# HGRN head-pair pipeline: finer Pool semaphores, reordered weight splits on ScalarE and VectorE, earlier output-projection matmuls on TensorE

A Trainium2 kernel in raw Bass, reviewed for correctness before it was run.

## The reference

~~~python
import math
import jax, jax.numpy as jnp
from jax import lax
import numpy as np
D_MODEL = 1024
BATCH = 1
SEQ = 256
DEPTH = 2
N_A_LAYERS = DEPTH // 2
N_B_LAYERS = DEPTH - N_A_LAYERS
EPS = 1e-6
D_FF = 2816
FFN_RES = 0.5
HGRN_HEADS = 8
HGRN_EXPAND = 128
HGRN_F_DIM = HGRN_HEADS * HGRN_EXPAND
HGRN_V_HEAD = D_MODEL // HGRN_HEADS
HGRN_CHUNK = 64
HGRN_IN_DIM = 2 * HGRN_F_DIM + 2 * D_MODEL
DIFF_HEADS = 8
DIFF_HEAD_DIM = D_MODEL // (2 * DIFF_HEADS)
DIFF_V_DIM = 2 * DIFF_HEAD_DIM
DIFF_Q_DIM = 2 * DIFF_HEADS * DIFF_HEAD_DIM
DIFF_KV_DIM = 2 * DIFF_HEADS * DIFF_HEAD_DIM + DIFF_HEADS * DIFF_V_DIM
Q_BLOCK = 128
N_BUCKETS = 32
MAX_DISTANCE = 128
kernel_name = "yoco_hgrn2_diffattn_macaron"
def rmsnorm(x, w):
    xf = x.astype(jnp.float32)
    y = xf * lax.rsqrt(jnp.mean(xf * xf, axis=-1, keepdims=True) + EPS)
    return (y * w.astype(jnp.float32)).astype(x.dtype)
def swiglu(x, w_in, w_out):
    g, u = jnp.split(x @ w_in, 2, axis=-1)
    return (jax.nn.silu(g) * u) @ w_out
def to_heads(t, n_heads):
    b, s, _ = t.shape
    return t.reshape(b, s, n_heads, -1).transpose(0, 2, 1, 3)
def chunk_gated_recurrence(q, k, v, logf):
    b_, h_, s_, dk = q.shape
    dv = v.shape[-1]
    c = HGRN_CHUNK
    n = s_ // c
    q = q.reshape(b_, h_, n, c, dk)
    k = k.reshape(b_, h_, n, c, dk)
    v = v.reshape(b_, h_, n, c, dv)
    bcum = jnp.cumsum(logf.reshape(b_, h_, n, c, dk), axis=3)
    b_last = bcum[:, :, :, -1:, :]
    b_mid = bcum[:, :, :, c // 2 - 1:c // 2, :]
    u = jnp.einsum('bhncd,bhnce->bhnde', k * jnp.exp(b_last - bcum), v)
    decay = jnp.exp(b_last[:, :, :, 0, :])
    def step(s, xs):
        dec, un = xs
        return dec[..., None] * s + un, s
    s0 = jnp.zeros((b_, h_, dk, dv), jnp.float32)
    _, s_prev = lax.scan(step, s0, (jnp.moveaxis(decay, 2, 0), jnp.moveaxis(u, 2, 0)))
    s_prev = jnp.moveaxis(s_prev, 0, 2)
    o_inter = jnp.einsum('bhncd,bhnde->bhnce', q * jnp.exp(bcum), s_prev)
    qi = q * jnp.exp(bcum - b_mid)
    ki = k * jnp.exp(b_mid - bcum)
    a = jnp.einsum('bhncd,bhnmd->bhncm', qi, ki)
    mask = jnp.tril(jnp.ones((c, c), dtype=bool))
    a = jnp.where(mask, a, 0.0)
    o_intra = jnp.einsum('bhncm,bhnme->bhnce', a, v)
    return (o_inter + o_intra).reshape(b_, h_, s_, dv)
def hgrn2_mixer(h, w_in, lb, gnorm_w, w_out):
    b_, s_, _ = h.shape
    q, f, i, g = jnp.split(h @ w_in, [HGRN_F_DIM, 2 * HGRN_F_DIM, 2 * HGRN_F_DIM + D_MODEL], axis=-1)
    q = jax.nn.silu(q.astype(jnp.float32))
    f = lb + (1.0 - lb) * jax.nn.sigmoid(f.astype(jnp.float32))
    k = 1.0 - f
    o = chunk_gated_recurrence(to_heads(q, HGRN_HEADS), to_heads(k, HGRN_HEADS),
                               to_heads(i.astype(jnp.float32), HGRN_HEADS),
                               to_heads(jnp.log(f), HGRN_HEADS))
    o = o.transpose(0, 2, 1, 3)
    gate = jax.nn.silu(g.astype(jnp.float32)).reshape(b_, s_, HGRN_HEADS, HGRN_V_HEAD)
    o = rmsnorm(o, gnorm_w) * gate
    return (o.reshape(b_, s_, D_MODEL).astype(h.dtype) @ w_out).astype(h.dtype)
def t5_bucket(rel):
    n = jnp.maximum(rel, 0)
    max_exact = N_BUCKETS // 2
    nf = jnp.maximum(n, 1).astype(jnp.float32)
    large = max_exact + (jnp.log(nf / max_exact) / math.log(MAX_DISTANCE / max_exact)
                         * (N_BUCKETS - max_exact)).astype(jnp.int32)
    large = jnp.minimum(large, N_BUCKETS - 1)
    return jnp.where(n < max_exact, n, large)
def shared_kv(h, kv_norm_w, w_kv):
    kv = rmsnorm(h, kv_norm_w) @ w_kv
    hd = DIFF_HEADS * DIFF_HEAD_DIM
    k1, k2, v = jnp.split(kv, [hd, 2 * hd], axis=-1)
    return (to_heads(k1, DIFF_HEADS), to_heads(k2, DIFF_HEADS), to_heads(v, DIFF_HEADS))
def diff_attention(h, k1, k2, v, w_q, lam_p, subln_w, w_out, rel_bias, lambda_init):
    b_, s_, _ = h.shape
    scale = DIFF_HEAD_DIM ** -0.5
    q1, q2 = jnp.split(h @ w_q, 2, axis=-1)
    nb = s_ // Q_BLOCK
    def blocks(t):
        t = (to_heads(t, DIFF_HEADS) * scale).astype(h.dtype)
        return t.reshape(b_, DIFF_HEADS, nb, Q_BLOCK, DIFF_HEAD_DIM).transpose(2, 0, 1, 3, 4)
    lp = lam_p.astype(jnp.float32)
    lam = jnp.exp(jnp.sum(lp[0] * lp[1])) - jnp.exp(jnp.sum(lp[2] * lp[3])) + lambda_init
    k_pos = jnp.arange(s_, dtype=jnp.int32)
    table = rel_bias.astype(jnp.float32)
    def one_block(args):
        q1c, q2c, blk = args
        q_pos = blk * Q_BLOCK + jnp.arange(Q_BLOCK, dtype=jnp.int32)
        rel = q_pos[:, None] - k_pos[None, :]
        bias = table[t5_bucket(rel)].transpose(2, 0, 1)[None]
        causal = rel >= 0
        def probs(qc, kk):
            sc = jnp.einsum('bhqd,bhkd->bhqk', qc, kk).astype(jnp.float32) + bias
            return jax.nn.softmax(jnp.where(causal, sc, -jnp.inf), axis=-1)
        p = probs(q1c, k1) - lam * probs(q2c, k2)
        return jnp.einsum('bhqk,bhke->bhqe', p.astype(v.dtype), v)
    o = lax.map(one_block, (blocks(q1), blocks(q2), jnp.arange(nb, dtype=jnp.int32)))
    o = o.transpose(1, 0, 3, 2, 4).reshape(b_, s_, DIFF_HEADS, DIFF_V_DIM)
    o = rmsnorm(o, subln_w) * (1.0 - lambda_init)
    return (o.reshape(b_, s_, D_MODEL) @ w_out).astype(h.dtype)
def setup_inputs(seed: int = 0) -> dict:
    key = jax.random.key(seed)
    ks = jax.random.split(key, 16)
    f32 = jnp.float32
    def nrm(k, shape, fan_in):
        return jax.random.normal(k, shape, f32) * fan_in ** -0.5
    def gain(k, shape):
        return 1.0 + 0.02 * jax.random.normal(k, shape, f32)
    return {
        "x": jax.random.normal(ks[0], (BATCH, SEQ, D_MODEL), f32),
        "norm_w": gain(ks[1], (DEPTH, 3, D_MODEL)),
        "ffn_w_in": nrm(ks[2], (DEPTH, 2, D_MODEL, 2 * D_FF), D_MODEL),
        "ffn_w_out": nrm(ks[3], (DEPTH, 2, D_FF, D_MODEL), D_FF),
        "hgrn_w_in": nrm(ks[4], (N_A_LAYERS, D_MODEL, HGRN_IN_DIM), D_MODEL),
        "hgrn_lower_bounds": 0.1 * jax.random.normal(ks[5], (DEPTH, HGRN_F_DIM), f32),
        "hgrn_gnorm_w": gain(ks[6], (N_A_LAYERS, HGRN_V_HEAD)),
        "hgrn_w_out": nrm(ks[7], (N_A_LAYERS, D_MODEL, D_MODEL), D_MODEL),
        "kv_norm_w": gain(ks[8], (D_MODEL,)),
        "w_kv": nrm(ks[9], (D_MODEL, DIFF_KV_DIM), D_MODEL),
        "rel_bias": 0.5 * jax.random.normal(ks[10], (N_BUCKETS, DIFF_HEADS), f32),
        "diff_w_q": nrm(ks[11], (N_B_LAYERS, D_MODEL, DIFF_Q_DIM), D_MODEL),
        "diff_lambda": 0.1 * jax.random.normal(ks[12], (N_B_LAYERS, 4, DIFF_HEAD_DIM), f32),
        "diff_subln_w": gain(ks[13], (N_B_LAYERS, DIFF_V_DIM)),
        "diff_w_out": nrm(ks[14], (N_B_LAYERS, D_MODEL, D_MODEL), D_MODEL),
        "final_norm_w": gain(ks[15], (D_MODEL,)),
    }
def reference(x, norm_w, ffn_w_in, ffn_w_out, hgrn_w_in, hgrn_lower_bounds, hgrn_gnorm_w,
              hgrn_w_out, kv_norm_w, w_kv, rel_bias, diff_w_q, diff_lambda, diff_subln_w,
              diff_w_out, final_norm_w):
    lbs = jnp.cumsum(jax.nn.softmax(hgrn_lower_bounds.astype(jnp.float32), axis=0), axis=0)
    h = x
    k1 = k2 = v = None
    for l in range(DEPTH):
        h = h + FFN_RES * swiglu(rmsnorm(h, norm_w[l, 0]), ffn_w_in[l, 0], ffn_w_out[l, 0])
        hn = rmsnorm(h, norm_w[l, 1])
        if l < N_A_LAYERS:
            h = h + hgrn2_mixer(hn, hgrn_w_in[l], lbs[l], hgrn_gnorm_w[l], hgrn_w_out[l])
        else:
            j = l - N_A_LAYERS
            lambda_init = 0.8 - 0.6 * math.exp(-0.3 * l)
            h = h + diff_attention(hn, k1, k2, v, diff_w_q[j], diff_lambda[j], diff_subln_w[j],
                                   diff_w_out[j], rel_bias, lambda_init)
        h = h + FFN_RES * swiglu(rmsnorm(h, norm_w[l, 2]), ffn_w_in[l, 1], ffn_w_out[l, 1])
        if l == N_A_LAYERS - 1:
            k1, k2, v = shared_kv(h, kv_norm_w, w_kv)
    return rmsnorm(h, final_norm_w)
_drawn_inputs = setup_inputs
def setup_inputs(seed=0):
    import zlib
    import numpy as np
    out = dict(_drawn_inputs(seed))
    spreads = {}
    factors = {'hgrn_lower_bounds': 6.85,
     'hgrn_gnorm_w': 4.164,
     'kv_norm_w': 4.4,
     'diff_subln_w': 5.939,
     'final_norm_w': 2.862}
    for name, (base, spread) in spreads.items():
        noise = np.random.default_rng([zlib.crc32(name.encode()), seed]).standard_normal(out[name].shape)
        drawn = base * np.exp(spread * noise) if base else spread * noise
        out[name] = __import__('jax').numpy.asarray(drawn.astype(out[name].dtype))
    for name, factor in factors.items():
        out[name] = (out[name] * factor).astype(out[name].dtype)
    return out
~~~

## The kernel before

This version passed the check below.

Parts that the change does not touch are left out, as marked.

~~~python
import math
import concourse.bass as bass
import numpy as np
from concourse import mybir
from concourse.alu_op_type import AluOpType as ALU
F32 = mybir.dt.float32
F32R = mybir.dt.float32r
U32 = mybir.dt.uint32
ACT = mybir.ActivationFunctionType
AX_X = mybir.AxisListType.X
ds = bass.ds
P = 128
EPS = 1e-6
MASKED = -3.0e38
CHUNK = 64
N_BUCKETS = 32
MAX_DISTANCE = 128
RING = 4
LOTS = 8
def shape_constants(T):
    ident = np.eye(P, dtype=np.float32)
    m, c = np.arange(P)[:, None], np.arange(P)[None, :]
# ... lines 23 to 33 left out
def trunk(nc, x, norm_w, ffn_w_in, ffn_w_out, hgrn_w_in, hgrn_lower_bounds, hgrn_gnorm_w,
          hgrn_w_out, kv_norm_w, w_kv, rel_bias, diff_w_q, diff_lambda, diff_subln_w,
          diff_w_out, final_norm_w, c_ident, c_causal, c_resets, c_onehot, out):
    _, T, D = x.shape
    F = ffn_w_out.shape[2]
    H = rel_bias.shape[1]
    KD, KF, TB = D // P, F // P, T // P
    NP_IN = F // 256
    NP_OUT = D // 256
    HP = H // 2
    DH = diff_lambda.shape[2]
    LAMBDA_INIT = 0.8 - 0.6 * math.exp(-0.3 * 1)
    assert T == 256 and D == 1024 and KF == 22 and H == 8 and DH == 64
    WHOLE = [(0, 4), (4, 4)]
    QUARTERS = [(0, [(0, 3), (3, 3)]), (6, [(0, 3), (3, 2)]),
                (11, [(0, 3), (3, 3)]), (17, [(0, 3), (3, 2)])]
    FFN_SLABS = 2 * NP_IN + 4 * NP_OUT
    S_FFN1 = 0
    S_HGRN = S_FFN1 + FFN_SLABS
    S_HOUT = S_HGRN + 4 * HP
    S_FFN2 = S_HOUT + NP_OUT
    S_KV = S_FFN2 + FFN_SLABS
    S_FFN3 = S_KV + 8
    S_DIFF = S_FFN3 + FFN_SLABS
    S_DOUT = S_DIFF + 4
    S_FFN4 = S_DOUT + NP_OUT
    S_END = S_FFN4 + FFN_SLABS
    FFNS = [(S_FFN1, 0), (S_FFN2, 1), (S_FFN3, 2), (S_FFN4, 3)]
    W_NORM = {0: 0, 1: KD, 2: 2 * KD, 3: 3 * KD, 4: 4 * KD, 5: 5 * KD, 6: 7 * KD}
    W_KV = 6 * KD
    W_LB = 8 * KD
    W_GN = 10 * KD
    W_SUB = W_GN + 1
    NCOL = W_SUB + 1
    VECTORS = [(norm_w.rearrange("l s (c p) -> (l s c) p", p=P), 0),
# ... lines 69 to 109 left out
    AX_, AY_ = at_hhi + 4 * KD * T, at_hlo + 4 * KD * T
# ... lines 111 to 124 left out
    kd_rows = scratch("kd_rows", [P, TB, 2, P], at_w + 512 + 3 * B2)
    a_T = scratch("a_T", [P, 2, TB, P], at_w + 512 + 4 * B2)
    state = scratch("state", [P, 2, 3, P], at_w + 512 + 5 * B2)
    fr, fg, kk, lg, bc, dm, dl, e0 = (
        scratch(n, [P, 2, T], at_z + j * B2) for j, n in enumerate(("fr", "fg", "kk", "lg", "bc", "dm", "dl", "e0")))
    e1, e2, e3, qr, sg, qq = (
        scratch(n, [P, 2, T], AX_ + j * B2) for j, n in enumerate(("e1", "e2", "e3", "qr", "sg", "qq")))
    qi, ki, kd, qe = (scratch(n, [P, 2, T], AY_ + j * B2) for j, n in enumerate(("qi", "ki", "kd", "qe")))
    o_sb = scratch("o_sb", [P, TB, 2, P], AY_ + 4 * B2)
    o_sq = scratch("o_sq", [P, TB, 2, P], AY_ + 5 * B2)
    bias = scratch("bias", [P, H, T], at_z)
    q_T = scratch("q_T", [P, 2 * HP, T], at_z + 8192)
    NS = P + T
    sc = scratch("sc", [P, 2, 2, NS], AX_)
    pr = scratch("pr", [P, 2, NS], AX_ + 4 * 4 * NS)
    pa = scratch("pa", [P, NS], AX_ + 6 * 4 * NS)
    p_T = scratch("p_T", [P, 2, NS], AY_)
    y_rows = scratch("y_rows", [P, TB, D], at_z)
    y_w = scratch("y_w", [P, KD, T], at_w)
    banks = [nc.alloc_psum_tensor(f"bank{b}", [P, 512], F32) for b in range(8)]
    bias_dram = nc.dram_tensor("bias_scratch", [H, T + P], F32, kind="Internal")
    bias_wide = nc.dram_tensor("bias_wide", [P, H * (T + P)], F32, kind="Internal")
    def sem(name):
        return nc.alloc_semaphore(name)
    lot_landed = [sem(f"lot_landed{j}") for j in range(LOTS)]
    hi_split, lo_split, slab_used = sem("hi_split"), sem("lo_split"), sem("slab_used")
    x_landed = [sem(f"x_landed{j}") for j in range(2)]
    vec_landed = [sem("vec_landed_sp"), sem("vec_landed_act")]
    ident_landed, hg_landed = sem("ident_landed"), sem("hg_landed")
    tab_landed, lam_landed = sem("tab_landed"), sem("lam_landed")
    ones_set, neg_set, aT_zeroed, brow_set = sem("ones_set"), sem("neg_set"), sem("aT_zeroed"), sem("brow_set")
    x_turned, vec_turned, cols_ready = sem("x_turned"), sem("vec_turned"), sem("cols_ready")
    brow_done, brow_ready, bias_stored, bias_widened, bias_landed = (
        sem("brow_done"), sem("brow_ready"), sem("bias_stored"), sem("bias_widened"), sem("bias_landed"))
    lb_step, lb_exp, lam_dot, lam_exp, lam_step = (
        sem("lb_step"), sem("lb_exp"), sem("lam_dot"), sem("lam_exp"), sem("lam_step"))
    resid_act = sem("resid_act")
    even_done, half_ready, resid_ready = sem("even_done"), sem("half_ready"), sem("resid_ready")
    xh_ready, xl_ready, kxh_ready, kxl_ready = (
        sem("xh_ready"), sem("xl_ready"), sem("kxh_ready"), sem("kxl_ready"))
    sumsq_step, stat_done, ms_ready, rstd_ready, diag_ready, rb_done, rb_ready = (
        sem("sumsq_step"), sem("stat_done"), sem("ms_ready"), sem("rstd_ready"), sem("diag_ready"),
        sem("rb_done"), sem("rb_ready"))
    gate_scaled, silu_ready, hid_ready, hidh_ready, hidl_ready = (
        sem("gate_scaled"), sem("silu_ready"), sem("hid_ready"), sem("hidh_ready"), sem("hidl_ready"))
    fr_ready, fsig_ready, f_ready, lg_ready, bc_ready, d_ready, k_ready = (
        sem("fr_ready"), sem("fsig_ready"), sem("f_ready"), sem("lg_ready"), sem("bc_ready"), sem("d_ready"), sem("k_ready"))
    qr_ready, qsig_ready, q_ready = sem("qr_ready"), sem("qsig_ready"), sem("q_ready")
    e_ready, ki_ready, kqd_ready = sem("e_ready"), sem("ki_ready"), sem("kqd_ready")
    coreA_done, kdr_ready, aT_ready, coreB_done, st_ready = (
        sem("coreA_done"), sem("kdr_ready"), sem("aT_ready"), sem("coreB_done"), sem("st_ready"))
    hv_ready, gsig_ready, hgate_ready = sem("hv_ready"), sem("gsig_ready"), sem("hgate_ready")
    o_done, o_ready, osq_ready, oss_ready, oms_ready, ors_ready, on_step = (
        sem("o_done"), sem("o_ready"), sem("osq_ready"), sem("oss_ready"), sem("oms_ready"), sem("ors_ready"), sem("on_step"))
    oT_done, oh_ready, ol_ready = sem("oT_done"), sem("oh_ready"), sem("ol_ready")
    kv_ready, qT_ready = sem("kv_ready"), sem("qT_ready")
    sc_done, sc_ready, nmx_ready, exp_ready, rcp_ready, rl_ready, pa_ready, pr_ready, pT_done, pT_ready = (
        sem("sc_done"), sem("sc_ready"), sem("nmx_ready"), sem("exp_ready"), sem("rcp_ready"), sem("rl_ready"),
        sem("pa_ready"), sem("pr_ready"), sem("pT_done"), sem("pT_ready"))
    yw_ready, y_turned, y_ready, y_stored = sem("yw_ready"), sem("y_turned"), sem("y_ready"), sem("y_stored")
    def fh(pair):
        return 2 * (pair % 2), 2 * (pair % 2) + 1
    def u_of(head, c):
        j = (c // 2) * 2 + head
        return banks[6 + c % 2][:, j * P:(j + 1) * P]
    def out_bank(m, c):
        return ((0, 1, 2, 3, 5, 6, 4, 7), (0, 1, 2, 3, 4, 6, 5, 7))[m][c]
    def turn_bank(m):
        return banks[(7, 5)[m]]
    block = nc.Block()
    block.__enter__()
    @block.sync
    def _(sp):
        def lot(s, i, b, src):
            m = 2 * s + b
            kc = src.shape[1]
            if m >= LOTS:
                sp.wait_ge(lo_split, m - LOTS + 1 + 8 * i)
            sp.dma_start(raw[:, m % LOTS, 0:kc, :], src).then_inc(lot_landed[m % LOTS], 16)
        def slab(s, i, w, k_first, lots, col):
            for b, (k0, kc) in enumerate(lots):
                lot(s, i, b, w[:, k_first + k0:k_first + k0 + kc, ds(col, 256)])
        def ffn(base, l, j):
            win = ffn_w_in[l, j].rearrange("(k p) n -> p k n", p=P)
            wout = ffn_w_out[l, j].rearrange("(k p) n -> p k n", p=P)
            def pair(s, i, col):
                slab(s, i, win, 0, WHOLE, col)
                slab(s + 1, i, win, 0, WHOLE, col + F)
            start = 0
            if base == 0:
                pair(0, 0, 0)
                slab(2, 0, win, 0, WHOLE, 256)
                sp.dma_start(table[:], rel_bias).then_inc(tab_landed, 16)
                sp.dma_start(onehot[:], c_onehot).then_inc(tab_landed, 16)
                sp.dma_start(lam_rows[:], diff_lambda[0].partition_broadcast(P)).then_inc(lam_landed, 16)
                sp.dma_start(causal[:], c_causal).then_inc(hg_landed, 16)
                sp.dma_start(resets[:], c_resets).then_inc(hg_landed, 16)
# ... lines 222 to 244 left out
        for dp in range(NP_OUT):
            slab(S_HOUT + dp, 0, who, 0, WHOLE, dp * 256)
        ffn(S_FFN2, 0, 1)
        wkv = w_kv.rearrange("(k p) n -> p k n", p=P)
# ... lines 249 to 266 left out
    def _(pe):
# ... lines 268 to 315 left out
        def ffn(base, f, r_in, r_out, stats):
# ... lines 317 to 345 left out
                    pe.wait_ge(hidl_ready, NP_IN * f + (NP_IN if q == 3 else NP_IN - 1))
                    features(s + q, i, lots, b, h_hi, h_lo, k_first=k_first, first=q == 0,
                             last=q == 3, middle=even_done if q == 3 else None)
            out_pair(sb, 0, 0, False)
            out_pair(sb + 4, 0, 2, False)
            out_pair(sb + 8, 0, 4, True)
            out_pair(sb + 12, 0, 6, True)
        def out_part(base, m, dp, g, k0, k1):
            o = banks[out_bank(m, 2 * dp + g)][:, 0:T]
            for k in range(k0, k1):
                if g == 0 and k % 4 == 0:
                    split_wait(base + dp, 0, k // 4)
                if g == 0:
                    pe.wait_ge(ol_ready, HP * m + k // 2 + 1)
                wc = slice(g * P, (g + 1) * P)
                ring = (base + dp) % RING
                ins = three(o, w_hi[:, ring, k, wc], w_lo[:, ring, k, wc], h_hi[:, k, :], h_lo[:, k, :],
                            k == 0, k == KD - 1)
            if k1 == KD:
                ins.then_inc(slab_used if g else even_done, 1)
        def mixer_out(base, m):
            for dp in range(NP_OUT):
                for g in range(2):
                    out_part(base, m, dp, g, KD - 2 if dp < NP_OUT - 1 else 0, KD)
        def turn_out(m, p):
            pe.wait_ge(on_step, (2 * (p + 1) if m == 0 else 2 * HP + p + 1))
            for head in range(2):
                for tb in range(TB):
                    ins = nc.tensor.transpose(turn_bank(m)[:, head * T + tb * P:head * T + (tb + 1) * P],
                                              o_sb[:, tb, head, :], ident[:])
            ins.then_inc(oT_done, 1)
        pe.wait_ge(ident_landed, 16)
        for c in range(KD):
            if c == 2:
                for q in range(2):
                    pe.wait_ge(vec_landed[q], 16 * 3)
                nc.tensor.transpose(banks[0][:, 0:NCOL], vec_rows[0:NCOL, :], ident[0:NCOL, 0:NCOL]).then_inc(vec_turned, 1)
            if c % 4 == 0:
                pe.wait_ge(x_landed[c // 4], 16)
            for tb in range(TB):
                ins = nc.tensor.transpose(banks[4 + c // 2][:, (c % 2) * T + tb * P:(c % 2) * T + (tb + 1) * P],
                                          x_rows[:, tb, c * P:(c + 1) * P], ident[:])
            if c % 2:
                ins.then_inc(x_turned, 1)
        pe.wait_ge(ones_set, 1)
        pe.wait_ge(cols_ready, 1)
        ffn(S_FFN1, 0, 0, 1, True)
        def core_a(i, after=True):
            pe.wait_ge(kqd_ready, i + 1)
            pe.wait_ge(ki_ready, i + 1)
            if after:
                pe.wait_ge(o_ready, i)
            for tb in range(TB):
                for head in range(2):
                    nc.tensor.transpose(banks[4][:, (2 * tb + head) * P:(2 * tb + head + 1) * P],
                                        kd[:, head, tb * P:(tb + 1) * P], ident[:])
            for head in range(2):
                for tb in range(TB):
                    t = slice(tb * P, (tb + 1) * P)
                    ins = mm(banks[5][:, (2 * head + tb) * P:(2 * head + tb + 1) * P], ki[:, head, t],
                             qi[:, head, t], start=True, stop=True)
            ins.then_inc(coreA_done, 1)
        def core_b(i):
            pe.wait_ge(kdr_ready, i + 1)
            pe.wait_ge(hv_ready, i + 1)
            for head in range(2):
                for c in range(3):
                    tok = slice(CHUNK * (c % 2), CHUNK * (c % 2) + CHUNK)
                    ins = mm(u_of(head, c), kd_rows[tok, c // 2, head, :],
                             hv[tok, c // 2, head * P:(head + 1) * P], start=True, stop=True)
            ins.then_inc(coreB_done, 1)
        def core_c(i):
            pe.wait_ge(aT_ready, i + 1)
            pe.wait_ge(st_ready, 6 * (i + 1))
            for tb in range(TB):
                for head in range(2):
                    lo = (2 * tb + head) * P
                    ins = mm(banks[4][:, lo:lo + P], a_T[:, head, tb, :], hv[:, tb, head * P:(head + 1) * P],
                             start=True, stop=tb == 0)
                    for c in (2 * tb, 2 * tb + 1):
                        if c:
                            rows = slice(CHUNK * (c % 2), CHUNK * (c % 2) + CHUNK)
                            ins = mm(banks[4][rows, lo:lo + P], qe[:, head, c * CHUNK:(c + 1) * CHUNK],
                                     state[:, head, c - 1, :], start=False, stop=True, skip_group_check=tb == 0)
            ins.then_inc(o_done, 1)
        features(S_HGRN, 0, WHOLE, two(banks[0]), x_hi, x_lo, act=x_chunk(1))
        stat(1)
        features(S_HGRN + 1, 0, WHOLE, two(banks[1]), x_hi, x_lo)
        spread(1)
        tokens(S_HGRN + 2, 0, banks[2], x_hi, x_lo)
        tokens(S_HGRN + 3, 0, banks[3], x_hi, x_lo)
        pe.wait_ge(fr_ready, 1)
        features(S_HGRN + 4, 0, WHOLE, two(banks[0]), x_hi, x_lo)
        core_a(0, after=False)
        def head_pair(s, i, n, last):
            pe.wait_ge(qr_ready, i + n)
            features(s + 1, i, WHOLE, two(banks[1]), x_hi, x_lo)
            core_b(i + n - 1)
            tokens(s + 2, i, banks[2], x_hi, x_lo)
            core_c(i + n - 1)
            pe.wait_ge(hgate_ready, i + n)
            tokens(s + 3, i, banks[3], x_hi, x_lo)
            if not last:
                pe.wait_ge(fr_ready, i + n + 1)
                features(s + 4, i, WHOLE, two(banks[0]), x_hi, x_lo)
                turn_out(0, i + n - 1)
                core_a(i + n)
        with pe.Fori(0, HP - 2) as i:
            head_pair(S_HGRN + 4, i, 1, False)
        last = HP - 1
        head_pair(S_HGRN + 4 * last, 0, last, True)
        turn_out(0, last - 1)
        pe.wait_ge(qr_ready, HP)
        out_part(S_HOUT, 0, 0, 0, 0, KD - 2)
        core_a(last)
        out_part(S_HOUT, 0, 0, 1, 0, KD - 2)
        core_b(last)
        pe.wait_ge(hgate_ready, HP)
        out_part(S_HOUT, 0, 1, 0, 0, KD - 2)
        core_c(last)
        out_part(S_HOUT, 0, 1, 1, 0, KD - 2)
        for g in range(2):
            out_part(S_HOUT, 0, 2, g, 0, KD - 2)
        turn_out(0, last)
        mixer_out(S_HOUT, 0)
        ffn(S_FFN2, 1, 2, 3, True)
        for j in range(8):
            if j >= 4:
                pe.wait_ge(kv_ready, j - 3)
            if j < 4:
                features(S_KV + j, 0, WHOLE, two(banks[j % 4]), kx_hi, kx_lo,
                         act=(kxl_ready, lambda k: k + 1) if j == 0 else None)
            else:
                tokens(S_KV + j, 0, banks[j % 4], kx_hi, kx_lo)
            if j == 0:
                stat(3)
            if j == 1:
                spread(3)
        pe.wait_ge(kv_ready, 8)
        ffn(S_FFN3, 2, 3, 4, False)
        def scores(h):
            pe.wait_ge(qT_ready, 2 if h < 4 else 4)
            if h >= 2:
                pe.wait_ge(sc_ready, 4 * (h - 1))
            rows = slice(DH * (h % 2), DH * (h % 2) + DH)
            for m in range(2):
                bank = banks[2 * (h % 2) + m]
                n = m * HP + h // 2
                mm(bank[:, 0:P], q_T[rows, n, 0:P], k_T[rows, n, 0:P], start=True, stop=True)
                ins = mm(bank[:, P:NS], q_T[rows, n, P:T], k_T[rows, n, 0:T], start=True, stop=True)
            ins.then_inc(sc_done, 1)
        def turn_probs(h):
            pe.wait_ge(pr_ready, 2 * (h + 1))
            for j in range(3):
                ins = nc.tensor.transpose(banks[4][:, j * P:(j + 1) * P], pr[:, h % 2, j * P:(j + 1) * P], ident[:])
            ins.then_inc(pT_done, 1)
        def values(h):
            pe.wait_ge(pT_ready, h + 1)
            if h >= 4 and h % 2 == 0:
                pe.wait_ge(o_ready, HP + h // 2 - 1)
            bank = banks[6 + (h // 2) % 2]
            vc = slice(h * P, (h + 1) * P)
            o0, o1 = (bank[:, (2 * tb + h % 2) * P:(2 * tb + h % 2 + 1) * P] for tb in range(2))
            mm(o0, p_T[:, h % 2, 0:P], v_all[:, 0, vc], start=True, stop=True)
            mm(o1, p_T[:, h % 2, P:2 * P], v_all[:, 0, vc], start=True, stop=False)
            ins = mm(o1, p_T[:, h % 2, 2 * P:NS], v_all[:, 1, vc], start=False, stop=True)
            if h % 2:
                ins.then_inc(o_done, 1)
        for j in range(4):
            features(S_DIFF + j, 0, WHOLE, two(banks[j]), x_hi, x_lo,
# ... lines 516 to 532 left out
        for dp in range(NP_OUT - 1):
            for g in range(2):
                out_part(S_DOUT, 1, dp, g, 0, KD - 2)
        mixer_out(S_DOUT, 1)
        ffn(S_FFN4, 3, 5, 6, True)
# ... lines 538 to 545 left out
    def _(act):
        A = nc.scalar.activation
# ... lines 548 to 618 left out
        for v, row in VECTORS[1::2]:
            act.dma_start(vec_rows[row:row + v.shape[0], :], v).then_inc(vec_landed[1], 16)
        act.wait_ge(ones_set, 1)
        A(small[:, 61:62], ones[:, 0:1], ACT.Copy)
        act.wait_ge(cols_ready, 1)
        act.wait_ge(resid_ready, 2)
        x_first(0)
        act.wait_ge(resid_ready, 4)
        x_first(1)
        resid_chunks(1)
        split_lot(0, 0, 0, 4)
        act.wait_ge(resid_ready, 8)
        x_first(4)
        x_first(5)
        split_lot(1, 0, 4, 4)
        resid_chunks(3)
        split(1, 0, WHOLE)
        for tb in range(TB):
            ins = A(x_rows[:, tb, :], x_rows[:, tb, :], ACT.Square, accum_out=m_sq[:, tb:tb + 1])
        ins.then_inc(stat_done, 1)
        for s in range(2, 4):
            split(s, 0, WHOLE)
        act.wait_ge(lb_step, 2)
        A(lb_tmp[:, 2:4, :], lb_tmp[:, 0:2, :], ACT.Exp).then_inc(lb_exp, 1)
        act.wait_ge(lam_dot, 1)
        A(lam4[:, 2:4], lam4[:, 0:2], ACT.Exp).then_inc(lam_exp, 1)
        act.wait_ge(brow_ready, 1)
        act.wait_ge(brow_set, 1)
        act.dma_start(bias_dram[:, :], bias_rows[:]).then_inc(bias_stored, 16)
        ffn(S_FFN1, 0, 1)
        act.wait_ge(bias_stored, 16)
        act.dma_start(bias_wide[:, :], bias_dram.ap().rearrange("h r -> (h r)").partition_broadcast(P)
                      ).then_inc(bias_widened, 16)
        def head_pair(s, i, prev, first):
            n = i + (0 if first else prev + 1)
            split(s + 4, i, WHOLE)
            act.wait_ge(fr_ready, n + 1)
            A(fg[:], fr[:], ACT.Sigmoid).then_inc(fsig_ready, 1)
            split(s + 5, i, WHOLE)
            act.wait_ge(qr_ready, n + 1)
            A(sg[:], qr[:], ACT.Sigmoid).then_inc(qsig_ready, 1)
            act.wait_ge(f_ready, n + 1)
            A(lg[:], fg[:], ACT.Ln).then_inc(lg_ready, 1)
            act.wait_ge(d_ready, n + 1)
            A(e2[:], dm[:], ACT.Exp, scale=-1.0).then_inc(e_ready, 1)
            A(e3[:], dl[:], ACT.Exp).then_inc(e_ready, 1)
            A(e1[:], dm[:], ACT.Exp).then_inc(e_ready, 1)
            A(e0[:], bc[:], ACT.Exp).then_inc(e_ready, 1)
            split(s + 6, i, WHOLE)
            if not first:
                o_square(i + prev + 1)
            split(s + 7, i, WHOLE)
            act.wait_ge(slab_used, s + 4 + 4 * i)
            if not first:
                act.wait_ge(on_step, 2 * (i + prev + 1))
            for tb in range(TB):
                ins = A(hgate[:, tb, :], banks[3][:, tb * 256:(tb + 1) * 256], ACT.Sigmoid, scale=r_col[:, tb:tb + 1])
            ins.then_inc(gsig_ready, 1)
            if not first:
                o_high(0, i + prev + 1, i + prev, cols[:, W_GN:W_GN + 1])
        head_pair(S_HGRN, 0, -1, True)
        with act.Fori(0, HP - 1) as i:
            head_pair(S_HGRN + 4, i, 0, False)
        o_square(HP)
        o_high(0, HP, HP - 1, cols[:, W_GN:W_GN + 1])
        mixer_out(S_HOUT, 2)
        ffn(S_FFN2, 1, 3)
        for j in range(8):
            split(S_KV + j + 4, 0, WHOLE)
        ffn(S_FFN3, 2, 4)
        act.wait_ge(bias_widened, 16)
        act.dma_start(bias[:], bass.AP(bias_wide, P - 1, [[H * (T + P) - 1, P], [T + P, H], [1, T]])
                      ).then_inc(bias_landed, 16)
        def exps(h):
            act.wait_ge(nmx_ready, h + 1)
            if h >= 1:
                act.wait_ge(rcp_ready, h)
            for m in range(2):
                for blk, (a, b) in enumerate(((0, P), (P, NS))):
                    j = 2 * m + blk
                    ins = A(sc[:, h % 2, m, a:b], sc[:, h % 2, m, a:b], ACT.Exp, bias=neg_mx[:, j:j + 1],
                            accum_out=p_sum[:, j:j + 1])
            ins.then_inc(exp_ready, 1)
        for j in range(3):
            split(S_DIFF + j + 4, 0, WHOLE)
        exps(0)
        split(S_DIFF + 7, 0, WHOLE)
        for h in range(H):
            if h + 1 < H:
                exps(h + 1)
            act.wait_ge(pT_done, h + 1)
            A(p_T[:, h % 2, :], banks[4][:, 0:NS], ACT.Copy).then_inc(pT_ready, 1)
            if h % 2:
                act.wait_ge(o_done, HP + h // 2 + 1)
                if h >= 3:
                    act.wait_ge(oT_done, HP + h // 2)
                    o_high(1, HP + h // 2, h // 2 - 1, sub_w)
                A(o_sb[:].rearrange("p b h e -> p (b h e)"), banks[6 + (h // 2) % 2][:], ACT.Copy).then_inc(o_ready, 1)
                o_square(HP + h // 2 + 1)
        o_high(1, 2 * HP, HP - 1, sub_w)
# ... lines 719 to 725 left out
    def _(dve):
        V = nc.vector
# ... lines 728 to 901 left out
        def a_evac(n):
            dve.wait_ge(coreA_done, n + 1)
            V.tensor_copy(kd_rows[:].rearrange("p b h e -> p (b h e)"), banks[4][:]).then_inc(kdr_ready, 1)
            V.copy_predicated(a_T[:].rearrange("p h b e -> p (h b) e"),
                              causal[:].bitcast(U32).unsqueeze(1).to_broadcast([P, 4, P]),
                              banks[5][:].rearrange("p (j e) -> p j e", j=4)).then_inc(aT_ready, 1)
        def b_evac(n):
            dve.wait_ge(coreB_done, n + 1)
            for head in range(2):
                V.tensor_copy(state[:, head, 0, :], u_of(head, 0)).then_inc(st_ready, 1)
            for c in (1, 2):
                for head in range(2):
                    dve.wait_ge(st_ready, 6 * n + 2 * c + head - 1)
                    V.scalar_tensor_tensor(state[:, head, c, :], state[:, head, c - 1, :],
                                           e0[:, head, c * CHUNK + CHUNK - 1:c * CHUNK + CHUNK],
                                           u_of(head, c), ALU.mult, ALU.add).then_inc(st_ready, 1)
        def c_evac(n):
            dve.wait_ge(o_done, n + 1)
            V.tensor_copy(o_sb[:].rearrange("p b h e -> p (b h e)"), banks[4][:]).then_inc(o_ready, 1)
        def head_pair(s, i, prev, first):
            n = i + (0 if first else prev + 1)
            pv = None if first else i + prev
            if first:
                ms(1)
                split(s + 4, i, WHOLE)
                diagonal(1)
                rb_copy(1)
                dve.wait_ge(rb_ready, 2)
            dve.wait_ge(slab_used, s + 1 + 4 * i)
            V.tensor_tensor(fr[:], pair_ap(banks[0][:]), bcast(rstd_b), ALU.mult).then_inc(fr_ready, 1)
            if not first:
                split(s + 4, i, WHOLE)
                a_evac(pv)
            dve.wait_ge(slab_used, s + 2 + 4 * i)
            V.tensor_tensor(qr[:], pair_ap(banks[1][:]), bcast(rstd_b), ALU.mult).then_inc(qr_ready, 1)
            split(s + 5, i, WHOLE)
            if not first:
                b_evac(pv)
            dve.wait_ge(fsig_ready, n + 1)
            for head in range(2):
                hc = 2 * n + head
                ins = V.tensor_scalar(fg[:, head, :], fg[:, head, :], small[:, ds(hc + 16, 1)], small[:, ds(hc + 8, 1)],
                                      ALU.mult, ALU.add)
            ins.then_inc(f_ready, 1)
            dve.wait_ge(f_ready, n + 1)
            V.tensor_scalar(kk[:], fg[:], -1.0, 1.0, ALU.mult, ALU.add).then_inc(k_ready, 1)
            dve.wait_ge(lg_ready, n + 1)
            V.tensor_tensor_scan(bc[:].rearrange("p h t -> p (h t)"), resets[:], lg[:].rearrange("p h t -> p (h t)"),
                                 0.0, ALU.mult, ALU.add).then_inc(bc_ready, 1)
            dve.wait_ge(bc_ready, n + 1)
            b3 = by_chunk(bc)
            V.tensor_tensor(by_chunk(dm), b3, b3[:, :, CHUNK // 2 - 1:CHUNK // 2].to_broadcast([P, 8, CHUNK]), ALU.subtract)
            V.tensor_tensor(by_chunk(dl), b3[:, :, CHUNK - 1:CHUNK].to_broadcast([P, 8, CHUNK]), b3, ALU.subtract).then_inc(d_ready, 1)
            split(s + 6, i, WHOLE)
            if not first:
                c_evac(pv)
            dve.wait_ge(slab_used, s + 3 + 4 * i)
            for tb in range(TB):
                ins = V.tensor_scalar(hv[:, tb, :], banks[2][:, tb * 256:(tb + 1) * 256], r_col[:, tb:tb + 1], None, ALU.mult)
            ins.then_inc(hv_ready, 1)
            if not first:
                o_norm(pv + 1, True)
            dve.wait_ge(e_ready, 4 * n + 1)
            dve.wait_ge(k_ready, n + 1)
            V.tensor_tensor(ki[:], kk[:], e2[:], ALU.mult).then_inc(ki_ready, 1)
            if not first:
                o_scale(pv + 1, True, 2 * (pv + 1))
            split(s + 7, i, WHOLE)
            dve.wait_ge(gsig_ready, n + 1)
            for tb in range(TB):
                ins = V.scalar_tensor_tensor(hgate[:, tb, :], banks[3][:, tb * 256:(tb + 1) * 256], r_col[:, tb:tb + 1],
                                             hgate[:, tb, :], ALU.mult, ALU.mult)
            ins.then_inc(hgate_ready, 1)
            if not first:
                o_low(0, pv + 1, pv, cols[:, W_GN:W_GN + 1])
        head_pair(S_HGRN, 0, -1, True)
        with dve.Fori(0, HP - 1) as i:
            head_pair(S_HGRN + 4, i, 0, False)
        last = HP - 1
        a_evac(last)
        b_evac(last)
        c_evac(last)
        o_norm(HP, True)
        dve.wait_ge(hgate_ready, HP)
        o_scale(HP, True, 2 * HP)
        o_low(0, HP, last, cols[:, W_GN:W_GN + 1])
        mixer_out(S_HOUT, 0, 2)
        ffn(S_FFN2, 1, 2, 3, True, 3)
        ms(3)
        split(S_KV + 4, 0, WHOLE)
        diagonal(3)
        rb_copy(3)
        dve.wait_ge(rb_ready, 4)
        for j in range(8):
            dve.wait_ge(slab_used, S_KV + j + 1)
            if j < 4:
                V.tensor_tensor(k_T[:, 2 * j:2 * j + 2, :], pair_ap(banks[j % 4][:]), bcast(rstd_b), ALU.mult).then_inc(kv_ready, 1)
            else:
                for tb in range(TB):
                    ins = V.tensor_scalar(v_all[:, tb, (j - 4) * 256:(j - 3) * 256], banks[j % 4][:, tb * 256:(tb + 1) * 256],
                                          r_col[:, tb:tb + 1], None, ALU.mult)
                ins.then_inc(kv_ready, 1)
            if j > 0:
                split(S_KV + j + 4, 0, WHOLE)
        ffn(S_FFN3, 2, 3, 4, False, 4)
        def add_bias(h):
            dve.wait_ge(sc_done, h + 1)
            for m in range(2):
                for blk, (a, b) in enumerate(((0, P), (P, NS))):
                    j = 2 * m + blk
                    V.tensor_tensor_reduce(out=sc[:, h % 2, m, a:b], in0=banks[2 * (h % 2) + m][:, a:b],
                                           in1=bias[:, h, P - a:T], scale=1.0, scalar=MASKED, op0=ALU.add, op1=ALU.max,
                                           accum_out=neg_mx[:, j:j + 1]).then_inc(sc_ready, 1)
            dve.wait_ge(sc_ready, 4 * (h + 1))
            V.tensor_scalar(neg_mx, neg_mx, -1.0, None, ALU.mult).then_inc(nmx_ready, 1)
        def q_evac(j):
# ... lines 1018 to 1047 left out
            for blk, (a, b) in enumerate(((0, P), (P, NS))):
                V.scalar_tensor_tensor(pr[:, h % 2, a:b], sc[:, h % 2, 1, a:b], p_rl[:, blk:blk + 1], pa[:, a:b],
                                       ALU.mult, ALU.add).then_inc(pr_ready, 1)
            if h % 2 and h >= 3:
                o_low(1, HP + h // 2, h // 2 - 1, sub_w)
            if h % 2 == 0 and h >= 2:
                o_norm(HP + h // 2, False)
                o_scale(HP + h // 2, False, 0)
        o_norm(2 * HP, False)
        o_scale(2 * HP, False, 0)
        o_low(1, 2 * HP, HP - 1, sub_w)
        mixer_out(S_DOUT, 1, 5)
        ffn(S_FFN4, 3, 5, 6, True, 6)
        ms(6)
        dve.wait_ge(y_turned, 1)
        dve.wait_ge(rstd_ready, 7)
        dve.wait_ge(y_ready, 2)
        for half in range(2):
            V.tensor_scalar(y_rows[:, 1, half * 512:(half + 1) * 512], banks[2 + half][:], r_col[:, 1:2], None,
                            ALU.mult).then_inc(y_ready, 1)
    @block.gpsimd
    def _(pool):
        G = nc.gpsimd
        G.memset(ones[:], 1.0).then_inc(ones_set, 1)
        G.memset(neg_half, -0.5).then_inc(neg_set, 1)
        G.memset(bias_rows[:, T:T + P], MASKED).then_inc(brow_set, 1)
        G.memset(a_T[:], 0.0).then_inc(aT_zeroed, 1)
        pool.wait_ge(neg_set, 1)
        def stats(r):
            pool.wait_ge(resid_ready, 8 * r + 1)
            G.tensor_tensor(sumsq[:], resid[:, 0, :], resid[:, 0, :], ALU.mult).then_inc(sumsq_step, 1)
            with pool.Fori(1, KD) as c:
                pool.wait_ge(resid_ready, c + 8 * r + 1)
                pool.wait_ge(sumsq_step, c * 2 + 15 * r - 16)
                G.tensor_tensor(square[:], resid[:, ds(c, 1), :], resid[:, ds(c, 1), :], ALU.mult).then_inc(sumsq_step, 1)
                pool.wait_ge(sumsq_step, c * 2 + 15 * r - 15)
                G.tensor_tensor(sumsq[:], sumsq[:], square[:], ALU.add).then_inc(sumsq_step, 1)
            pool.wait_ge(ms_ready, r + 1)
            G.tensor_tensor(r_col, m_sq, neg_half[:, 0:2], ALU.pow).then_inc(rstd_ready, 1)
        def o_rstd(n):
            pool.wait_ge(oms_ready, n)
            G.tensor_tensor(o_rs, o_ms, neg_half, ALU.pow).then_inc(ors_ready, 1)
        def head_pair(n, prev):
            pool.wait_ge(qsig_ready, n + 1)
            G.tensor_tensor(qq[:], qr[:], sg[:], ALU.mult).then_inc(q_ready, 1)
            pool.wait_ge(e_ready, 4 * n + 2)
            pool.wait_ge(k_ready, n + 1)
            if prev is not None:
                pool.wait_ge(o_done, prev + 1)
            G.tensor_tensor(kd[:], kk[:], e3[:], ALU.mult)
            pool.wait_ge(e_ready, 4 * n + 3)
            pool.wait_ge(q_ready, n + 1)
            G.tensor_tensor(qi[:], qq[:], e1[:], ALU.mult)
            pool.wait_ge(e_ready, 4 * n + 4)
            G.tensor_tensor(qe[:], qq[:], e0[:], ALU.mult).then_inc(kqd_ready, 1)
            if prev is not None:
                o_rstd(prev + 1)
        pool.wait_ge(ms_ready, 1)
        G.tensor_tensor(r_col, m_sq, neg_half[:, 0:2], ALU.pow).then_inc(rstd_ready, 1)
        stats(1)
        head_pair(0, None)
        with pool.Fori(1, HP) as n:
            head_pair(n, n - 1)
        o_rstd(HP)
        for r in (2, 3, 4):
            stats(r)
        for p in range(HP):
            o_rstd(HP + p + 1)
        stats(5)
        stats(6)
    block.__exit__(None, None, None)
_INS = ["x", "norm_w", "ffn_w_in", "ffn_w_out", "hgrn_w_in", "hgrn_lower_bounds", "hgrn_gnorm_w", "hgrn_w_out",
        "kv_norm_w", "w_kv", "rel_bias", "diff_w_q", "diff_lambda", "diff_subln_w", "diff_w_out", "final_norm_w"]
def kernel(**inputs):
    import concourse.bacc as _bacc
    from concourse.bass_utils import run_bass_kernel_spmd as _run
    nc = _bacc.Bacc("TRN2", target_bir_lowering=False, num_devices=1)
    arrays, args = {}, []
    given = {name: np.ascontiguousarray(inputs[name]) for name in _INS}
    given.update(shape_constants(given["x"].shape[1]))
    for name, a in given.items():
        arrays[f"in_{name}"] = a
        args.append(nc.dram_tensor(f"in_{name}", a.shape, mybir.dt.from_np(a.dtype), kind="ExternalInput").ap())
    shape = given["x"].shape
    args.append(nc.dram_tensor("out_y", shape, F32, kind="ExternalOutput").ap())
    trunk(nc, *args)
    r = _run(nc, [arrays], core_ids=[0])
    return r.results[0]["out_y"]
~~~

## The change

The change shortens the critical chain through each HGRN head pair. TensorE may start `core_a` as soon as `kd`, `qi` and `ki` exist, and only `core_c` waits for `qe`, so `kqd_ready` becomes `kqi_ready` and `qe_ready`. GpSimd runs the output-norm power before `qe`. ScalarE and VectorE do the norm work ahead of the weight split of slab `s + 6`, and part of the first output projection fills TensorE time before the third pair's turn.

~~~diff
--- before.py
+++ after.py
@@ -169,9 +169,9 @@
         sem("gate_scaled"), sem("silu_ready"), sem("hid_ready"), sem("hidh_ready"), sem("hidl_ready"))
     fr_ready, fsig_ready, f_ready, lg_ready, bc_ready, d_ready, k_ready = (
         sem("fr_ready"), sem("fsig_ready"), sem("f_ready"), sem("lg_ready"), sem("bc_ready"), sem("d_ready"), sem("k_ready"))
     qr_ready, qsig_ready, q_ready = sem("qr_ready"), sem("qsig_ready"), sem("q_ready")
-    e_ready, ki_ready, kqd_ready = sem("e_ready"), sem("ki_ready"), sem("kqd_ready")
+    e_ready, ki_ready, kqi_ready, qe_ready = sem("e_ready"), sem("ki_ready"), sem("kqi_ready"), sem("qe_ready")
     coreA_done, kdr_ready, aT_ready, coreB_done, st_ready = (
         sem("coreA_done"), sem("kdr_ready"), sem("aT_ready"), sem("coreB_done"), sem("st_ready"))
     hv_ready, gsig_ready, hgate_ready = sem("hv_ready"), sem("gsig_ready"), sem("hgate_ready")
     o_done, o_ready, osq_ready, oss_ready, oms_ready, ors_ready, on_step = (
@@ -390,9 +390,9 @@
         pe.wait_ge(ones_set, 1)
         pe.wait_ge(cols_ready, 1)
         ffn(S_FFN1, 0, 0, 1, True)
         def core_a(i, after=True):
-            pe.wait_ge(kqd_ready, i + 1)
+            pe.wait_ge(kqi_ready, i + 1)
             pe.wait_ge(ki_ready, i + 1)
             if after:
                 pe.wait_ge(o_ready, i)
             for tb in range(TB):
@@ -415,8 +415,9 @@
                              hv[tok, c // 2, head * P:(head + 1) * P], start=True, stop=True)
             ins.then_inc(coreB_done, 1)
         def core_c(i):
             pe.wait_ge(aT_ready, i + 1)
+            pe.wait_ge(qe_ready, i + 1)
             pe.wait_ge(st_ready, 6 * (i + 1))
             for tb in range(TB):
                 for head in range(2):
                     lo = (2 * tb + head) * P
@@ -453,13 +454,15 @@
         with pe.Fori(0, HP - 2) as i:
             head_pair(S_HGRN + 4, i, 1, False)
         last = HP - 1
         head_pair(S_HGRN + 4 * last, 0, last, True)
+        pe.wait_ge(qr_ready, HP)
+        out_part(S_HOUT, 0, 0, 0, 0, KD - 4)
         turn_out(0, last - 1)
-        pe.wait_ge(qr_ready, HP)
-        out_part(S_HOUT, 0, 0, 0, 0, KD - 2)
+        out_part(S_HOUT, 0, 0, 1, 0, KD - 4)
         core_a(last)
-        out_part(S_HOUT, 0, 0, 1, 0, KD - 2)
+        for g in range(2):
+            out_part(S_HOUT, 0, 0, g, KD - 4, KD - 2)
         core_b(last)
         pe.wait_ge(hgate_ready, HP)
         out_part(S_HOUT, 0, 1, 0, 0, KD - 2)
         core_c(last)
@@ -663,11 +666,11 @@
             A(e2[:], dm[:], ACT.Exp, scale=-1.0).then_inc(e_ready, 1)
             A(e3[:], dl[:], ACT.Exp).then_inc(e_ready, 1)
             A(e1[:], dm[:], ACT.Exp).then_inc(e_ready, 1)
             A(e0[:], bc[:], ACT.Exp).then_inc(e_ready, 1)
-            split(s + 6, i, WHOLE)
             if not first:
                 o_square(i + prev + 1)
+            split(s + 6, i, WHOLE)
             split(s + 7, i, WHOLE)
             act.wait_ge(slab_used, s + 4 + 4 * i)
             if not first:
                 act.wait_ge(on_step, 2 * (i + prev + 1))
@@ -951,9 +954,8 @@
             dve.wait_ge(bc_ready, n + 1)
             b3 = by_chunk(bc)
             V.tensor_tensor(by_chunk(dm), b3, b3[:, :, CHUNK // 2 - 1:CHUNK // 2].to_broadcast([P, 8, CHUNK]), ALU.subtract)
             V.tensor_tensor(by_chunk(dl), b3[:, :, CHUNK - 1:CHUNK].to_broadcast([P, 8, CHUNK]), b3, ALU.subtract).then_inc(d_ready, 1)
-            split(s + 6, i, WHOLE)
             if not first:
                 c_evac(pv)
             dve.wait_ge(slab_used, s + 3 + 4 * i)
             for tb in range(TB):
@@ -965,8 +967,9 @@
             dve.wait_ge(k_ready, n + 1)
             V.tensor_tensor(ki[:], kk[:], e2[:], ALU.mult).then_inc(ki_ready, 1)
             if not first:
                 o_scale(pv + 1, True, 2 * (pv + 1))
+            split(s + 6, i, WHOLE)
             split(s + 7, i, WHOLE)
             dve.wait_ge(gsig_ready, n + 1)
             for tb in range(TB):
                 ins = V.scalar_tensor_tensor(hgate[:, tb, :], banks[3][:, tb * 256:(tb + 1) * 256], r_col[:, tb:tb + 1],
@@ -1092,17 +1095,17 @@
             G.tensor_tensor(qq[:], qr[:], sg[:], ALU.mult).then_inc(q_ready, 1)
             pool.wait_ge(e_ready, 4 * n + 2)
             pool.wait_ge(k_ready, n + 1)
             if prev is not None:
-                pool.wait_ge(o_done, prev + 1)
+                pool.wait_ge(coreA_done, prev + 1)
             G.tensor_tensor(kd[:], kk[:], e3[:], ALU.mult)
             pool.wait_ge(e_ready, 4 * n + 3)
             pool.wait_ge(q_ready, n + 1)
-            G.tensor_tensor(qi[:], qq[:], e1[:], ALU.mult)
+            G.tensor_tensor(qi[:], qq[:], e1[:], ALU.mult).then_inc(kqi_ready, 1)
             pool.wait_ge(e_ready, 4 * n + 4)
-            G.tensor_tensor(qe[:], qq[:], e0[:], ALU.mult).then_inc(kqd_ready, 1)
             if prev is not None:
                 o_rstd(prev + 1)
+            G.tensor_tensor(qe[:], qq[:], e0[:], ALU.mult).then_inc(qe_ready, 1)
         pool.wait_ge(ms_ready, 1)
         G.tensor_tensor(r_col, m_sq, neg_half[:, 0:2], ALU.pow).then_inc(rstd_ready, 1)
         stats(1)
         head_pair(0, None)
~~~

## The check

The check is the build for the chip, then a run in the instruction-level simulator with its race detector on. The run must end, and the outputs must be finite and agree with the reference within bounds. The ways it can end:

A. it passes
B. a data race: two accesses to the same memory (SBUF, PSUM or DRAM) that nothing orders, a PSUM bank conflict among them
C. a semaphore race: a wait that different increments can meet, or an increment or clear that is not ordered with a wait and can change what the wait sees
D. deadlock or hang: instructions wait on each other for ever, whether the build finds the cycle, the simulator stops, or the run times out
E. NaN or inf turns up in an output or on the way
F. wrong values: finite, but they differ from the reference by more than the check allows
G. a read of memory that was never written or still holds another tile's data, or an access out of bounds
H. the build refuses the kernel: no space, an operand or instruction that the hardware rules do not allow, or a check of the builder such as low-precision accumulation
I. the chip stops the program with an error

## The review, before the run

Notation: n is the head pair, 0 to 3. ACT, DVE and Pool handle pair n in trip n. PE runs `core_b(n)` and `core_c(n)` in its trip n+1.

**`e0` between ACT and Pool (least trusted).** `e0` is one `[P, 2, T]` buffer with no second copy. ACT writes it each trip with `A(e0[:], bc[:], ACT.Exp)`. Pool reads it in `G.tensor_tensor(qe[:], qq[:], e0[:], ALU.mult)`, and DVE reads it in `b_evac`.

The write in trip n+1 must follow Pool's read for pair n. In the old code the path was `qe(n)` → `kqd_ready` → `core_a(n)` → `coreA_done` → `a_evac(n)` → `d_ready` → ACT's `act.wait_ge(d_ready, n + 1)`.

Now `core_a` waits for `kqi_ready`, which `qi` raises before `qe` is issued. The only signal from `qe` is `qe_ready`, and its only waiter is `core_c(n)`. What ACT waits for before writing `e0(n+1)`:
- `fr_ready`, `qr_ready`, `f_ready` and `d_ready` come from DVE in trip n+1, before `c_evac(n)`. They cover `coreA_done` and `coreB_done` of pair n but not `o_done`.
- `split(s + 4)` and `split(s + 5)` reuse ring slots, so they need the f and q slabs of pair n+1. PE finishes both before `core_c(n)`.
- `ors_ready` for that trip is raised by `o_rstd(prev + 1)`, which now precedes `qe`.
- Pool's next instruction, `qq(n+1)`, raises `q_ready`, which neither ACT's nor DVE's `head_pair` awaits.

With numbers: `qe(0)` reads `e0` and raises `qe_ready` to 1. PE looks at that only at `core_c(0)`, after `tokens(s + 2)`. ACT's trip 1 can write `e0` once `d_ready` is 2, which needs `coreA_done` 1 and `coreB_done` 1 only. The read and the write are unordered, and pairs 1 and 2 repeat this. In practice the read normally finishes far earlier, so values are likely right, but a happens-before detector should report it. The Trainium skill's architecture overview says engines synchronise only through semaphores, so this distance in time is not an order.

**`e0` read by DVE.** Safe. `b_evac(n)` no longer gets read-after-write order through `kqd_ready`, but DVE's `gsig_ready` wait in trip n follows ACT's `e0`. The next write follows `b_evac(n)` through `d_ready`.

**`kd`, `qi`.** Safe. The readers are in `core_a(n-1)`, and `pool.wait_ge(coreA_done, prev + 1)` covers both.

**`qe` rewrite.** Safe. `o_rstd(prev + 1)` waits for `oms_ready`, which follows `c_evac` and its `o_done` wait.

**`kk`, `qr`, `sg`, `e1`, `e3`.** Safe. Their Pool readers precede or are `qi`, so `kqi_ready` → `coreA_done` → `a_evac` still orders the rewrites. `qq` stays on Pool in order.

**Counts.** `kqi_ready` and `qe_ready` each rise once per pair, to 4. Waits are `i + 1`, at most 4. Each has one raising engine. No `kqd_ready` user remains in the shown code.

**Deadlock.** `core_c(n)` needs `qe(n)`, which needs `o_rstd(n)`, which needs `c_evac(n-1)` and `core_c(n-1)`. This descends to pair 0, which has no `o_rstd`. ACT's `o_square` now precedes `split(s + 6)`, and DVE's `c_evac` now also precedes its own, so neither waits on the other in a circle. The split order per slab is unchanged.

**Early `out_part`.** k = 0..3 needs `ol_ready` 2, which needs `turn_out(0, 1)`, already done in the loop. k = 4, 5 needs `ol_ready` 3, after `turn_out(0, 2)`. `pe.wait_ge(qr_ready, HP)` protects banks 0 and 1. `start` at k = 0 and `stop` at KD-1 each occur once, and g = 1 follows g = 0's split waits. `turn_out` uses bank 7 and `core_a` uses 4 and 5, so no open group is disturbed.

**Shapes, dtypes, numerics.** Unchanged; the product order over k is the same.

A 0.15, B 0.77, C 0.02, D 0.03, E 0.005, F 0.01, G 0.005, H 0.005, I 0.005

Forecast: B

## The result

The version failed with a data race.

~~~text
RaceCondition: Single-core race (core 0)
WRITE(qq_98) without proper synchronization with prior op READ(qq_98) which is Pool instruction #30, but this WRITE is only synchronized with Pool instructions through #29.
Prior Instruction I-10458 :  PL TensorTensor wait:S[e_ready]>=4 out=[dt.float32@qe_102_set:[[512, 128], [1, 512]]] in=[dt.float32@qq_98_set:[[512, 128], [1, 512]], dt.float32@e0_92_set:[[512, 128], [1, 512]]] op=AluOpType.mult  update:S[qe_ready]++1
Current Instruction I-10467 :  PL TensorTensor wait:S[qsig_ready]>=R[Pool_tmp_10464] out=[dt.float32@qq_98_set:[[512, 128], [1, 512]]] in=[dt.float32@qr_96_set:[[512, 128], [1, 512]], dt.float32@sg_97_set:[[512, 128], [1, 512]]] op=AluOpType.mult  update:S[q_ready]++1
~~~

## The repair

A later version passed the same check. Against the failing version:

~~~diff
--- before.py
+++ after.py
@@ -660,18 +660,20 @@
             split(s + 5, i, WHOLE)
             act.wait_ge(qr_ready, n + 1)
             A(sg[:], qr[:], ACT.Sigmoid).then_inc(qsig_ready, 1)
             act.wait_ge(f_ready, n + 1)
             A(lg[:], fg[:], ACT.Ln).then_inc(lg_ready, 1)
             act.wait_ge(d_ready, n + 1)
             A(e2[:], dm[:], ACT.Exp, scale=-1.0).then_inc(e_ready, 1)
             A(e3[:], dl[:], ACT.Exp).then_inc(e_ready, 1)
             A(e1[:], dm[:], ACT.Exp).then_inc(e_ready, 1)
+            if not first:
+                act.wait_ge(qe_ready, i + prev + 1)
             A(e0[:], bc[:], ACT.Exp).then_inc(e_ready, 1)
             if not first:
                 o_square(i + prev + 1)
             split(s + 6, i, WHOLE)
             split(s + 7, i, WHOLE)
             act.wait_ge(slab_used, s + 4 + 4 * i)
             if not first:
                 act.wait_ge(on_step, 2 * (i + prev + 1))
             for tb in range(TB):
@@ -1086,18 +1088,20 @@
                 pool.wait_ge(sumsq_step, c * 2 + 15 * r - 15)
                 G.tensor_tensor(sumsq[:], sumsq[:], square[:], ALU.add).then_inc(sumsq_step, 1)
             pool.wait_ge(ms_ready, r + 1)
             G.tensor_tensor(r_col, m_sq, neg_half[:, 0:2], ALU.pow).then_inc(rstd_ready, 1)
         def o_rstd(n):
             pool.wait_ge(oms_ready, n)
             G.tensor_tensor(o_rs, o_ms, neg_half, ALU.pow).then_inc(ors_ready, 1)
         def head_pair(n, prev):
             pool.wait_ge(qsig_ready, n + 1)
+            if prev is not None:
+                pool.wait_ge(qe_ready, prev + 1)
             G.tensor_tensor(qq[:], qr[:], sg[:], ALU.mult).then_inc(q_ready, 1)
             pool.wait_ge(e_ready, 4 * n + 2)
             pool.wait_ge(k_ready, n + 1)
             if prev is not None:
                 pool.wait_ge(coreA_done, prev + 1)
             G.tensor_tensor(kd[:], kk[:], e3[:], ALU.mult)
             pool.wait_ge(e_ready, 4 * n + 3)
             pool.wait_ge(q_ready, n + 1)
             G.tensor_tensor(qi[:], qq[:], e1[:], ALU.mult).then_inc(kqi_ready, 1)
~~~

## Which parts matter

Each of these was run through the same check:

- only the part of the repair at lines 669 to 669 (from `A(e0[:], bc[:], ACT.Exp).then_inc(e_ready, 1)`) of the failing version: failed with a data race, as before
- only the part of the repair at lines 1095 to 1095 (from `G.tensor_tensor(qq[:], qr[:], sg[:], ALU.mult).then_inc(q_ready, 1)`) of the failing version: failed with a data race ("RaceCondition: Single-core race (core 0) / WRITE(e0_92) without proper synchronization with prior op READ(e0_92) which is Pool instruction #30, but this WRITE is only synchronized with Pool instructions through #29. / Prior Instruction I-10458 :  PL TensorTensor wait:S[e_ready]>=4 out=[dt.float32@qe_102_set:[[512, 128], [1, 512]]] in=[dt.float32@qq_98_set:[[512, 128], [1, 512]], dt.float32@e0_92_set:[[512, 128], [1, 512]]] op=AluOpType.mult  update:S[qe_ready]++1")

## Why

**The fault.** In the version before the change, `qe` raised `kqd_ready`, and `core_a` waited for it. That one wait also protected what `qe` reads, `qq` and `e0`. The change raises `kqi_ready` one instruction earlier, from `qi`, and moves `core_a` to it. The new `qe_ready` is awaited only in `core_c`, which is too late to order either rewrite.

**The reported race, on `qq`.** The prior instruction waits for `S[e_ready]>=4`, a constant. It is the `qe` of `head_pair(0, None)`, where `4 * n + 4` is 4. The current instruction is the `qq` multiply in the `Fori` body, since its wait value is a register. The first `qq` write after pair 0 belongs to trip n = 1.

That write waits for `qsig_ready` 2. The chain behind it runs backwards as follows:
- ACT's second `sg` waits for `qr_ready` 2.
- DVE issues that `qr` after `a_evac(0)`, which waits for `coreA_done` 1.
- `core_a(0)` now waits for `kqi_ready` 1, from `qi(0)`.

In pair 0 `qi` and `qe` are adjacent on Pool, so "only synchronized with Pool instructions through #29" fits `qi` as #29, with `qe` as #30. In the old code the same chain ended at `qe(0)`. Sharing the Pool queue does not satisfy the checker.

**The second race, on `e0`.** ACT's `A(e0[:], bc[:], ACT.Exp)` in the next trip waits for `d_ready` 2. That also leads back to `coreA_done` and `coreB_done` of pair 0, and not to its `qe_ready` or `o_done`. The run with only the Pool part of the repair reports it: `WRITE(e0_92)` against the same reader, I-10458, again "through #29".

**The repair.** Both added waits are needed, and the runs of parts decide this.
- `pool.wait_ge(qe_ready, prev + 1)` before `qq` waits for the previous pair's `qe`. Alone, it leaves the `e0` race.
- `act.wait_ge(qe_ready, i + prev + 1)` before `e0` asks for 1, 2 and 3 in the three loop trips, since `prev` is 0. Alone, the run fails as before. ACT issues `sg` earlier in the trip than `e0`, so this wait cannot order the `qq` write that `sg` releases.

Each wait adds a real completion order between the read and the rewrite; neither merely hides the report. They close no cycle, because `qe` of the previous pair needs only earlier work. The repaired version passed.

**Lines that have nothing to do with it.** The earlier `out_part` calls, the moved `split(s + 6, i, WHOLE)`, the `coreA_done` wait before `kd` and the `core_c` wait for `qe_ready` all stand unchanged in the passing version. The place of `o_rstd` before `qe` stands too. It plays no part in the two reports, since pair 0 runs no `o_rstd`; in later pairs an `o_rstd` after `qe` might have carried an order (not run).

**Not settled.** Whether either race changes a value is not shown, because the runs stopped at the detector. Putting the `kqi_ready` increment back on `qe` in place of `qe_ready`, with the `core_c` wait for `qe_ready` dropped, should also restore both orders, at the cost of the earlier `core_a` start (not run).

## On a chip

The `e0` race could do harm: ACT and Pool are separate engines with no semaphore between this read and this write, and the Trainium skill's architecture overview calls unsynchronised access to the same memory a real hazard, though the long work between them makes a bad value unlikely. The `qq` race probably would not: by the skill's GPSIMD reference each Q7 core serves the same 16 partitions of every instruction and finishes its share before it starts the next, so here each core overwrites only partitions that it has itself finished with. No chip run is shown.

## The review in hindsight

The letter was right, and the deciding step was sound. The review followed the old path from `qe` through `kqd_ready`, `core_a` and `a_evac` to ACT's `d_ready` wait, and saw that it now starts at `qi`. The partial run with only the Pool wait confirms that `e0` race with the same reader.

It missed the race that the tool reported first. The step that went wrong is "`qq` stays on Pool in order." It assumed that two instructions on one engine order themselves for the checker. The code argues against that: Pool waits for its own semaphores in `pool.wait_ge(q_ready, n + 1)` before `qi`, and on `sumsq_step` in `stats`.

In its `e0` section the review even looked at `qq(n+1)`, but there only for the semaphore it raises, not for the buffer it overwrites. Tracing `qsig_ready` back through `sg`, `qr` and `a_evac` to `core_a` would have ended at `kqi_ready`, just short of `qe`. A repair drawn from the review alone might have been just the ACT wait, which by itself still fails.

## What to carry to other kernels

When a completion signal moves to an earlier instruction, list every buffer that the instructions behind it read, and trace each later rewrite back to a semaphore raised by the last reader or by a later compute instruction on its engine, or to an explicit drain of that engine; check what they write against its later readers too. Do this for rewrites on the same engine too: this race detector does not take queue order on Pool as an order between a read and the next write. One signal may have protected several buffers, so finding one broken order does not end the search; here both waits of the repair were needed and neither sufficed alone.
